# A change to a kernel

A Trainium2 kernel in raw Bass. Each change is traced through the code before it is run; then its result is given, and at the end why.

## The inputs

From the reference program:

~~~python
D_MODEL = 1024
BATCH = 1
SEQ = 1024
DEPTH = 2
QBLOCK = 128
WINDOW = 128
EPS = 1e-6
ROPE_THETA = 10000.0
MLA_HEADS = D_MODEL // 128
MLA_Q_RANK = D_MODEL // 4
MLA_KV_RANK = D_MODEL // 8
MLA_NOPE = 64
MLA_ROPE = 32
MLA_V = 64
SWA_HEADS = D_MODEL // 128
SWA_KV_HEADS = SWA_HEADS // 4
SWA_HEAD_DIM = 64
FOX_HEADS = D_MODEL // 64
FOX_HEAD_DIM = 64
FOX_WIDTH = FOX_HEADS * FOX_HEAD_DIM
FORGET_BIAS_INIT = 2.0
EVEN_WIDTH = MLA_HEADS * MLA_V + SWA_HEADS * SWA_HEAD_DIM
EVEN_SPLITS = (MLA_Q_RANK, MLA_KV_RANK, MLA_ROPE, SWA_HEADS * SWA_HEAD_DIM,
               SWA_KV_HEADS * SWA_HEAD_DIM, SWA_KV_HEADS * SWA_HEAD_DIM, EVEN_WIDTH)
ODD_SPLITS = (FOX_WIDTH, FOX_WIDTH, FOX_WIDTH, FOX_HEADS, FOX_WIDTH)
N_EVEN = (DEPTH + 1) // 2
N_ODD = DEPTH // 2
DEPTH_2 = 1
MIX_WIDTH = D_MODEL
MLSTM_WIDTH = D_MODEL // 2
MLSTM_HEADS = 4
MLSTM_HEAD_DIM = MLSTM_WIDTH // MLSTM_HEADS
CHUNK = 64
CONV_WIDTH = 4
POOL_WIDTH = MIX_WIDTH - MLSTM_WIDTH
MEM_LEN = 256
def setup_inputs(seed=0):
    out = dict(first_inputs(seed))
    for name, value in second_inputs(seed + 1).items():
        if name != "x":
            out[name + "_2"] = value
    return out
def setup_inputs(seed=0):
    import zlib
    import numpy as np
    out = dict(_drawn_inputs(seed))
    spreads = {}
    factors = {'e_g_in': 3.056,
     'e_g_q_a': 8.0,
     'e_g_kv_a': 8.0,
     'e_sinks': 36.514,
     'b_i_2': 64.0,
     'head_norm_g_2': 4.912,
     'router_bias_2': 2.912,
     'ln_moe_b_2': 2.853,
     'o_g_in': 8.0,
     'o_b_f': 5.364,
     'pool_scale_2': 3.677}
    for name, (base, spread) in spreads.items():
        noise = np.random.default_rng([zlib.crc32(name.encode()), seed]).standard_normal(out[name].shape)
        drawn = base * np.exp(spread * noise) if base else spread * noise
        out[name] = __import__('jax').numpy.asarray(drawn.astype(out[name].dtype))
    for name, factor in factors.items():
        out[name] = (out[name] * factor).astype(out[name].dtype)
    return out
~~~

## The kernel

This version passes the check below. Parts that the changes do not touch are left out, as marked.

~~~python
from contextlib import ExitStack
import concourse.bass as bass
from concourse import mybir
F32 = mybir.dt.float32
BF16 = mybir.dt.bfloat16
I32 = mybir.dt.int32
U32 = mybir.dt.uint32
ALU = mybir.AluOpType
ACT = mybir.ActivationFunctionType
AXX = mybir.AxisListType.X
MUL, ADD, SUB, MAX, MIN = ALU.mult, ALU.add, ALU.subtract, ALU.max, ALU.min
S = 1024
D = 1024
NT = 8
NK = 8
EPS = 1e-6
LN_EPS = 1e-5
ALPHA = 2.0 ** 0.25
# ... lines 19 to 36 left out
C_TI = 896
# ... lines 38 to 42 left out
KW = 256
class Event:
    def __init__(self, sem, base=0):
        self.sem, self.base, self.n = sem, base, 0
    def block(self, n):
        at = self.n
        self.n += n
        return at
    def again(self, n=0):
        at = self.block(n)
        return Event(self.sem, self.base + at)
# ... lines 54 to 60 left out
    def wait_ge(self, event, value):
        if value > self.seen.get(id(event), 0):
            self.eng.wait_ge(event.sem, event.base + value)
            self.seen[id(event)] = value
class Chain:
    def __init__(self, eng, sem):
        self.eng, self.sem, self.n = eng, sem, 0
# ... lines 68 to 70 left out
    def done(self):
        self.eng.wait_ge(self.sem, self.n)
def program(nc, x, positions, e_g_in, e_w_in, e_g_q_a, e_w_q_up, e_g_kv_a, e_w_kv_up, e_sinks, e_w_out,
# ... lines 74 to 78 left out
    with ctx:
        def event(name):
            return Event(ctx.enter_context(nc.semaphore(name)))
        vec, act, pe, pool, sync = nc.vector, nc.scalar, nc.tensor, nc.gpsimd, nc.sync
# ... lines 83 to 86 left out
        IDX = ctx.enter_context(nc.sbuf_tensor("slots", [128, 32], I32))
        PUT = ctx.enter_context(nc.sbuf_tensor("places", [128, 32], I32))
# ... lines 89 to 96 left out
        x5 = nc.dram_tensor("x5_scratch", (S + 384, D), F32).ap()
# ... lines 98 to 104 left out
        HT = area(32 * KW).rearrange("p (k s) -> p k s", k=8)
        OT = area(32 * KW).rearrange("p (k s) -> p k s", k=8)
        WR = [area(16 * KW) for _ in range(4)]
        X0 = top[0]
        XB = [area(4 * KW) for _ in range(3)]
        SCR = area(60 * KW)
        CST = area(C_N)
# ... lines 112 to 114 left out
        def scr(kb, words):
            return SCR[:, int(kb * KW):int(kb * KW) + words]
        def bank(b, n=1):
            return PS[:, 512 * b:512 * (b + n)]
# ... lines 119 to 156 left out
        turns = (0, 2, 3, 1)
# ... lines 158 to 167 left out
        V = Waits(vec)
        C = Waits(act)
        P = Waits(pe)
        G = Waits(pool)
        Y = Waits(sync)
        vs = Chain(vec, c_v.sem)
        cs = Chain(act, c_a.sem)
        gs = Chain(pool, event("pool_step").sem)
        sq_done, eps_done, pow_done = event("squares_summed"), event("variance"), event("root")
        xn_done, x_turned = event("tile_normed"), event("tile_turned")
        ht_a, ht_v = event("turned_out_by_act"), event("turned_out_by_dve")
        proj_done, res_done = event("projected"), event("added")
        d_x = [event(f"x_landed_{i}") for i in range(3)]
        d_sx = [event(f"x_stored_{i}") for i in range(3)]
        d_sn = [event(f"normed_stored_{i}") for i in range(2)]
        d_c = event("constants_landed")
        d_pos = event("positions_landed")
        d_g = event("gains_landed")
# ... lines 186 to 193 left out
        def load(dst, src, event):
            sync.dma_start(dst, src, allow_slow_non_contiguous=True).then_inc(event.sem, 16)
# ... lines 196 to 198 left out
        def root(y, v):
            return pool.tensor_tensor(y, v, mhalf[:, 0:v.shape[1]], ALU.pow)
# ... lines 201 to 204 left out
        XN = [scr(52, 1024), scr(56, 1024)]
# ... lines 206 to 339 left out
        def act_entry_squares(t):
            C.wait_ge(d_x[t % 3], 16 * (t // 3 + 1))
            C.wait_ge(x_turned, 2 * t - 2)
            act.activation(XN[t % 2], XB[t % 3], ACT.Square, scale=1.0 / 32.0,
                           accum_out=ent[t % 3][:, 0:1]).then_inc(sq_done.sem, 1)
        def act_entry():
            act_entry_squares(0)
            act_entry_squares(1)
            for i in range(NT + 2):
                if i >= 2:
# ... lines 350 to 354 left out
                    act.activation(cn[:, 256:384], lb[:, 256:384], ACT.Square, scale=128.0 ** -0.5,
                                   accum_out=s[:, 1:2]).then_inc(lat_sq.sem, 1)
# ... lines 357 to 510 left out
        class Pairs:
# ... lines 512 to 544 left out
            def turned(self, eng, key):
# ... lines 546 to 740 left out
        def act_mla_exponentials(s):
            n, a8 = 128 * (s % 8 + 1), at8[s % 6]
            for h in range(2):
# ... lines 744 to 747 left out
                act.activation(mla.weights(s, h)[:, 0:n], bank(2 * h, 2)[:, 0:n], ACT.Exp, bias=a8[:, h:h + 1],
                               accum_out=a8[:, 2 + h:3 + h]).then_inc(ex_done.sem, 1)
# ... lines 750 to 902 left out
        def act_swa():
# ... lines 904 to 906 left out
            for s in range(32 + 3):
                if s < 32:
# ... lines 909 to 911 left out
                    for h in range(2):
                        act.activation(sw3[:, h, lo:256], sw3[:, h, lo:256], ACT.Exp, bias=a8[:, h:h + 1],
                                       accum_out=a8[:, 4 + h:5 + h])
# ... lines 915 to 994 left out
        class Step:
            def __init__(self, sq):
                self.eps, self.pow, self.xn = eps_done.block(NT), pow_done.block(NT), xn_done.block(NT)
                self.sq = sq_done.block(NT) if sq else None
                self.turn, self.a, self.v = x_turned.block(2 * NT), ht_a.block(NT), ht_v.block(NT)
                self.proj, self.res = proj_done.block(NT), res_done.block(NT)
# ... lines 1001 to 1017 left out
        def act_out_squares(st, i, stored):
# ... lines 1019 to 1022 left out
            act.activation(XN[i % 2], XB[i % 3], ACT.Square, scale=1.0 / 32.0,
                           accum_out=ent[i % 3][:, 0:1]).then_inc(sq_done.sem, 1)
# ... lines 1025 to 1057 left out
            def bank(self, p, i):
                return bank((7 * (p - self.first) + i) % 4)
# ... lines 1060 to 1092 left out
        def pe_out_pairs(st, names, before, more=None, ahead=None, late={}, begun=0, behind=None, turned=None):
# ... lines 1094 to 1132 left out
        def act_pairs_rms(st, before, stored, made=0, ahead=None):
# ... lines 1134 to 1150 left out
        def act_pairs_ln(st, before, xb, ahead=None, between=None, behind=None):
# ... lines 1152 to 1201 left out
        def dve_pairs_rms(st, names, before, xb, gains, made=0):
# ... lines 1203 to 1241 left out
        def pool_pairs(st, names, before, xb, root_of, last=None):
# ... lines 1243 to 1296 left out
        def act_shares(i, dst, b, lo=0, hi=512):
            C.wait_ge(shares_made, i + 1)
            act.activation(dst[:, lo:hi], b[:, lo:hi], ACT.Copy).then_inc(shares_out.sem, 1)
# ... lines 1300 to 1306 left out
        def sp_out1():
# ... lines 1308 to 1311 left out
            for t in range(NT):
                Y.wait_ge(res_done, out1.res + t + 1)
                sync.dma_start(x1[128 * t:128 * t + 128, :], XB[t % 3]).then_inc(d_sx[t % 3].sem, 16)
                if t + 3 < NT:
                    Y.wait_ge(xn_done, out1.xn + t + 1)
# ... lines 1317 to 1335 left out
        NLK = tiled(XB[2][:, 0:128], 8)
# ... lines 1337 to 1467 left out
        def pe_fox_unit(unit, ks=range(8)):
# ... lines 1469 to 1476 left out
        def act_fox_unit(unit):
# ... lines 1478 to 1480 left out
            act.activation((QF, KF)[j][0][:, 512 * n:512 * n + 512], fox_bank(unit), ACT.Copy,
                           scale=(0.125, 1.0)[j]).then_inc(ring_a.sem, 1)
# ... lines 1483 to 1513 left out
        def act_quad_first(n):
# ... lines 1515 to 1518 left out
            act.activation(c11, bank(6 + 7 * n % 2), ACT.Copy, scale=f).then_inc(quad_a.sem, 1)
        def act_gate_tanh(q):
            for n in range(2):
                C.wait_ge(quad_v, 14 * q + (7, 5)[n])
                C.wait_ge(gates_done, 2 * q - 1 + n)
                act.activation(GX[n], OT[:, q, 512 * n:512 * n + 512], ACT.Tanh, scale=0.5).then_inc(tanh_done.sem, 1)
# ... lines 1525 to 1688 left out
        def act_fox_scores(u, blocks):
            p, g = u // 2, u % 2
            for b, h in blocks:
                if b < 4 * g:
# ... lines 1693 to 1695 left out
                    act.activation(sx(g, h, b, 0)[:, 0, :], fox_bank(("s", u, b, h)), ACT.Identity,
                                   bias=NLK[:, b, 2 * p + h:2 * p + h + 1]).then_inc(ring_a.sem, 1)
# ... lines 1698 to 1703 left out
        def act_fox():
# ... lines 1705 to 1709 left out
            act.activation(NLC[0:16, :], NLC[0:16, :], ACT.Ln, bias=1.0).then_inc(ff_exp.sem, 1)
# ... lines 1711 to 1713 left out
            for u in range(FOX_STEPS):
# ... lines 1715 to 1717 left out
                if u % 2:
                    C.wait_ge(vt_turned, u)
                    C.wait_ge(st_pv, u - 1)
                    act.activation(VF[:, 0:4, :], tiled(bank(4), 4), ACT.Copy).then_inc(vt_a.sem, 1)
                    C.wait_ge(vt_turned, u + 1)
                    act.activation(VF[:, 4:8, :], tiled(bank(5), 4), ACT.Copy).then_inc(vt_a.sem, 1)
# ... lines 1724 to 1803 left out
        def dve_fox():
# ... lines 1805 to 1825 left out
            vec.tensor_scalar(XB[2][:, 0:128], bank(5)[:, 0:128], -1.0, None, MUL).then_inc(lc_out.sem, 1)
# ... lines 1827 to 1893 left out
        def sp_out2():
# ... lines 1895 to 1897 left out
            for t in range(NT):
                Y.wait_ge(xn_done, out2.xn + t + 1)
                sync.dma_start(x2[128 * t:128 * t + 128, :], XN[t % 2]).then_inc(d_sn[t % 2].sem, 16)
# ... lines 1901 to 1914 left out
            def bank(self, key):
                i = self.of[key][0]
                if self.first is not None:
                    return bank(self.first if i == 0 else 6 + (i - 1) % 2)
                return bank(6 + i % 2)
# ... lines 1920 to 1950 left out
        PSC = stats(4)
# ... lines 1952 to 1975 left out
        order = mix_order(0)[:1] + [(("ig", 0), "v"), (("ig", 1), "v")] + mix_order(0)[1:] + [("so", "v")]
# ... lines 1977 to 2065 left out
        def act_mix_tanh(h, w):
            C.wait_ge(conv_done, 2 * h + w + 1)
            C.wait_ge(silu_done, 2 * h + w)
            act.activation(EX, CV[h % 2][w], ACT.Tanh, scale=0.5).then_inc(conv_exp.sem, 1)
        def act_mix_qk(h, w, n):
# ... lines 2071 to 2073 left out
            act.activation(zb[:, 3 + 512 * n:515 + 512 * n], mix.bank(("qk"[w], h, n)), ACT.Copy).then_inc(f_a.sem, 1)
        def act_mix_vo(h, t):
# ... lines 2076 to 2080 left out
            act.activation(VO[h % 2][:, t, 130:258], zb[:, 128:256], ACT.Tanh, scale=0.5).then_inc(f_a.sem, 1)
# ... lines 2082 to 2154 left out
        def act_mix_gates_1():
# ... lines 2156 to 2160 left out
            act.activation(EXg, EXg, ACT.Ln, bias=1.0).then_inc(gate_act.sem, 1)
# ... lines 2162 to 2282 left out
        def act_mix_turned(i):
            h, t = i // 8, i % 8
            C.wait_ge(hn_turned, i + 1)
            act.activation(OT[:, h, 128 * t:128 * t + 128], bank(4)[:, 0:128], ACT.Copy).then_inc(hn_out.sem, 1)
        def act_mixer():
# ... lines 2288 to 2305 left out
            for s in range(32 + 1):
                if s < 32:
                    h, t = s // 8, s % 8
                    C.wait_ge(em_mask, s + 1)
                    act.activation(EM[s % 4], EM[s % 4], ACT.Exp, bias=GC[:, t, h:h + 1]).then_inc(em_exp.sem, 1)
# ... lines 2311 to 2325 left out
        def dve_chunk(i):
# ... lines 2327 to 2352 left out
            vec.tensor_scalar(s[:, 10:11], s[:, 9:10], LN_EPS, None, ADD).then_inc(ch_eps.sem, 1)
# ... lines 2354 to 2394 left out
        def pool_mixer():
            for i in range(32):
                s = NUM[i % 5][:, 136:152]
                G.wait_ge(ch_eps, i + 1)
                root(s[:, 11:12], s[:, 10:11]).then_inc(ch_root.sem, 1)
# ... lines 2400 to 2417 left out
        def act_pools(s):
            for piece in POOLS.get(s, ()):
                if piece[0] == "u":
# ... lines 2421 to 2426 left out
                    act.activation(UP[1 - g % 2][:, 512 * n:512 * n + 512], mix.bank(piece), ACT.Copy).then_inc(f_a.sem, 1)
                else:
                    g = piece[1]
                    C.wait_ge(z_done, 24)
                    for n in range(2):
                        mix.made(C, ("pm", g, n))
                        act.activation(OT[:, 4 + g, 512 * n:512 * n + 512], mix.bank(("pm", g, n)), ACT.Identity,
                                       scale=PSC[:, g:g + 1]).then_inc(f_a.sem, 1)
# ... lines 2435 to 2455 left out
        lnst = [stats(18) for _ in range(3)]
        GN_L, BN_L = scr(44, 1024), scr(48, 1024)
        def dve_layer_stats(s, buf, eps=LN_EPS):
# ... lines 2459 to 2463 left out
            vec.tensor_scalar(s[:, 14:15], s[:, 13:14], eps, None, ADD).then_inc(eps_done.sem, 1)
        def sp_out_ln(st, src, *dst, late=None):
            for t in range(NT):
                if t == NT - 1 and late is not None:
                    late()
                Y.wait_ge(xn_done, st.xn + t + 1)
                for d in dst:
                    sync.dma_start(d[128 * t:128 * t + 128, :], XN[t % 2]).then_inc(d_sn[t % 2].sem, 16)
                if t + 3 < NT:
                    load_tile(src, t + 3, st)
        def dve_layer_norm(st, t, gains, stored, per):
            s, buf, xn = lnst[t % 3], XB[t % 3], XN[t % 2]
            V.wait_ge(d_g, gains)
            V.wait_ge(x_turned, st.turn + 2 * t - 2)
            if t >= 2:
                V.wait_ge(d_sn[t % 2], stored[t % 2] + per * (t // 2))
            vs(vec.scalar_tensor_tensor(xn, buf, s[:, 12:13], GN_L, SUB, MUL))
            V.wait_ge(pow_done, st.pow + t + 1)
            vs.done()
            if t == NT - 1:
                vec.scalar_tensor_tensor(xn[:, 0:512], xn[:, 0:512], s[:, 15:16], BN_L[:, 0:512], MUL,
                                         ADD).then_inc(xn_half.sem, 1)
                vec.scalar_tensor_tensor(xn[:, 512:1024], xn[:, 512:1024], s[:, 15:16], BN_L[:, 512:1024], MUL,
                                         ADD).then_inc(xn_done.sem, 1)
            else:
                vec.scalar_tensor_tensor(xn, xn, s[:, 15:16], BN_L, MUL, ADD).then_inc(xn_done.sem, 1)
        def dve_pairs_ln(st, names, before, gains, stored, per=16):
# ... lines 2491 to 2548 left out
        order = [(("k", j, c), "a") for j in range(2) for c in range(4)]
# ... lines 2550 to 2590 left out
        def act_cross_quad(n):
            C.wait_ge(qx_made, 7 * n + 1)
            act.activation(cross_places(n)[0], bank(7 * n % 4), ACT.Copy, scale=1.0 / 16.0).then_inc(qx_first.sem, 1)
# ... lines 2594 to 2661 left out
        def pe_cross():
# ... lines 2663 to 2679 left out
            for s in range(NT + 2):
                if s < NT:
                    P.wait_ge(xe_done, s - 1)
                    sc = bank(2 * (s % 2), 2)
                    for h in range(4):
                        for k in range(2):
                            m = mm(sc[:, 256 * h:256 * h + 256], OT[:, 2 * h + k, 128 * s:128 * s + 128], KX[:, 2 * h + k, :],
                                   k == 0, k == 1)
                    m.then_inc(xs_done.sem, 1)
                for c in CROSS_VALUES.get(s, ())[:2]:
# ... lines 2690 to 2696 left out
                for c in CROSS_VALUES.get(s, ())[2:]:
# ... lines 2698 to 2700 left out
        def pe_cross_values(g, c):
# ... lines 2702 to 2706 left out
            for k in range(2):
                m = mm(bank(6 + n % 2), VX[:, k, 128 * c:128 * c + 128], HT[:, 2 * (c // 2) + k, 512 * g:512 * g + 512],
                       k == 0, k == 1)
            m.then_inc(xv_done.sem, 1)
        def act_cross_values(g, c):
            if c % 2 == 0:
                C.wait_ge(xv_done, 8 * g + c + 1)
                act.activation(OT[:, c, 512 * g:512 * g + 512], bank(6), ACT.Copy).then_inc(ox_a.sem, 1)
        def dve_cross_values(g, c):
            if c % 2:
                V.wait_ge(xv_done, 8 * g + c + 1)
                vec.tensor_copy(OT[:, c, 512 * g:512 * g + 512], bank(7)).then_inc(ox_v.sem, 1)
        def act_cross_memory():
            for t in range(2):
                for half in range(2):
                    C.wait_ge(mem_turned, 2 * t + half + 1)
                    act.activation(MT[:, 4 * half:4 * half + 4, 128 * t:128 * t + 128], tiled(bank(4 + half), 4),
                                   ACT.Copy).then_inc(mem_a.sem, 1)
        def act_cross_keys(j, c):
            xu.made(C, ("k", j, c))
            act.activation(KX[:, 4 * j + c, :], xu.bank(("k", j, c))[:, 0:256], ACT.Copy).then_inc(f_a.sem, 1)
# ... lines 2728 to 2731 left out
        def act_cross():
# ... lines 2733 to 2739 left out
            for s in range(NT + 2):
                for c in CROSS_VALUES.get(s, ())[:2]:
                    act_cross_values(*c)
                if 1 <= s <= NT:
                    t = s - 1
                    C.wait_ge(px_turned, 2 * t + 1)
                    act.activation(HT[:, 0:4, 128 * t:128 * t + 128], tiled(bank(4), 4), ACT.Copy).then_inc(px_a.sem, 1)
                if s < NT:
# ... lines 2748 to 2750 left out
                    for h in range(4):
                        m = act.activation(PX[s % 2][:, 256 * h:256 * h + 256], sc[:, 256 * h:256 * h + 256], ACT.Exp,
                                           bias=e[:, h:h + 1], accum_out=e[:, 4 + h:5 + h])
                    m.then_inc(xe_done.sem, 1)
                for c in CROSS_VALUES.get(s, ())[2:]:
                    act_cross_values(*c)
        def dve_cross():
# ... lines 2758 to 2766 left out
            for s in range(NT + 2):
# ... lines 2768 to 2771 left out
                for c in CROSS_VALUES.get(s, ())[:2]:
                    dve_cross_values(*c)
                if 1 <= s <= NT:
                    t = s - 1
                    V.wait_ge(px_turned, 2 * t + 2)
                    vec.tensor_copy(HT[:, 4:8, 128 * t:128 * t + 128], tiled(bank(5), 4)).then_inc(px_v.sem, 1)
# ... lines 2778 to 2786 left out
                for c in CROSS_VALUES.get(s, ())[2:]:
# ... lines 2788 to 2790 left out
        g_out4 = d_g.block(32)
        x_out4 = x_block()
        s_out4 = [d.block(32 * 4) for d in d_sn]
        x4_stored = over(*d_sn)
        r_done = event("routed")
        out4_over = over(res_done, xn_done, ht_a, ht_v, x_turned, r_done) + out4.over
        RS = [OT[:, n, 0:512] for n in range(2)]
        RBs = scr(0.5, 16)
        IO = scr(0.5625, 128)
        d_r = d_aug[3].again()
        WD = [scr(24, 2048), scr(32, 2048)]
        d_d = [d.again() for d in d_aug[0:2]]
        def load_expert(e):
            buf = wgu[e]
            load_k(buf[:, :, 0:256], w_gate_2[0][ORDER[e]], d_w[turns[e % 4]])
            load_k(buf[:, :, 256:512], w_up_2[0][ORDER[e]], d_w[turns[e % 4]])
        def load_down(e):
            load_k(tiled(WD[e % 2], 2), w_down_2[0][ORDER[e]], d_d[e % 2])
        def sp_out4():
            Y.wait_ge(qx_made, 28)
            load_expert(0)
            load_expert(1)
# ... lines 2813 to 2815 left out
            load(GN_L, row(ln_x_g_2[0]), d_g)
            load(BN_L, row(ln_x_b_2[0]), d_g)
            for t in range(3):
                load_tile(x3, t, out4)
            load(WF[:, :, 0:16], router_w_2.rearrange("(k p) c -> p k c", p=128), d_r)
            load(RBs, row(router_bias_2), d_r)
            load(IO, cst[:, C_N:C_N + 128], d_r)
            def first_down():
                Y.wait_ge(out4.made, 28)
                load_down(0)
                load_down(1)
            sp_out_ln(out4, x3, x4, x5, late=first_down)
            load_expert(2)
            load_expert(3)
        def pe_route(t):
# ... lines 2831 to 2833 left out
            elif t == 5:
                pe_route_sum(0, range(4))
            elif t == 6:
# ... lines 2837 to 2839 left out
            elif t == 7:
# ... lines 2841 to 2849 left out
        def act_route_most():
            act_shares(5, RS[1], bank(7), 0, 384)
            C.wait_ge(r_done, 7)
            act.activation(SCO[:, 0:112], bank(6)[:, 0:112], ACT.Exp, scale=-1.0).then_inc(r_exp.sem, 1)
# ... lines 2854 to 2867 left out
        GSL, WHO = rt(32), rt(32)
# ... lines 2869 to 2876 left out
        flag_done, r_grow, r_gs, gs_done = event("flag_known"), event("slot_gate_row"), event("slot_gates_summed"), event("slot_gates_known")
        def v3(a, c):
            return a.rearrange("p (t c) -> p t c", c=c)
        def act_route():
            act_shares(6, RS[1], bank(4), 384, 512)
            C.wait_ge(r_done, NT)
            act.activation(SCO[:, 112:128], bank(5)[:, 112:128], ACT.Exp, scale=-1.0).then_inc(r_exp.sem, 1)
            C.wait_ge(r_lo, 1)
            act.activation(tiled(WHERE, 16)[:, :, 32:64], tiled(BLK, 16), ACT.Identity,
                           scale=CST[:, C_TI:C_TI + 1]).then_inc(r_lo.sem, 1)
# ... lines 2887 to 2904 left out
        def dve_route():
# ... lines 2906 to 2911 left out
            for i_ in range(2):
                vs(vec.tensor_scalar(HIC[:, 8 * i_:8 * i_ + 8], CST[:, C_TI:C_TI + 8], CST[:, C_TI:C_TI + 1], -float(S),
# ... lines 2914 to 3006 left out
            vec.tensor_scalar(IDX[:, :], WHO, float(S), float(S - 1), ADD, MIN).then_inc(r_index.sem, 1)
            vs(vec.scalar_tensor_tensor(GSL, WHO, 0.0, KIND, ALU.is_ge, MUL))
            vs.done()
            vec.scalar_tensor_tensor(PUT[:, :], WHO, float(S), GSL, ADD, ADD).then_inc(r_index.sem, 1)
# ... lines 3011 to 3020 left out
            vs(vec.tensor_scalar(GM, GM, 1.0 / ALPHA, None, MUL))
# ... lines 3022 to 3033 left out
        def dve_slot_gates():
# ... lines 3035 to 3046 left out
            vec.tensor_reduce(GSL, bank(6)[:, 0:96].rearrange("p (i c) -> p c i", c=32), AXX, ADD).then_inc(gs_done.sem, 1)
            V.wait_ge(gs_done, 1)
        GEX = [scr(40, 2 * NS), scr(41.5, 2 * NS)]
        HTs = [scr(43 + 1.5 * i, 2 * NS) for i in range(3)]
        YS = [scr(48, 1024), scr(52, 1024), scr(20, 1024)]
        OTf = [OT[:, k, :] for k in range(8)]
        XG = OTf[0:4]
        XT = [tiled(A[:, 12288 + 2048 * i:12288 + 2048 * i + 8 * NS], 8) for i in range(2)]
        d_xg = [event(f"rows_landed_{i}") for i in range(4)]
        d_put = event("rows_added_to_tokens")
        xg_turned, xt_a, xt_v = event("rows_turned"), event("rows_out_by_act"), event("rows_out_by_dve")
        gu_half, gu_done, ge_exp, ht_done = event("gate_projected"), event("up_projected"), event("gate_tanh"), event("hidden")
        dn_done, ys_a, ys_v = event("down_projected"), event("down_out_by_act"), event("down_out_by_dve")
        g_moe = d_g.block(32)
# ... lines 3061 to 3063 left out
        def column(i):
            e = ORDER[2 * (i // 3)]
            return (2 * e, 2 * (e + 4), 2 * e + 1)[i % 3]
        def gather(j):
            c = block_of(j)
            G.wait_ge(xg_turned, 2 * (j - 3))
# ... lines 3070 to 3075 stand in the diff
            meet(G, out4_over)
            G.wait_ge(r_index, 1)
# ... lines 3078 to 3107 stand in the diff
                P.wait_ge(xt_a, j)
                P.wait_ge(xt_v, j)
            turn_tile(XG[j % 4], xg_turned, turned_bank(j), turned_bank(j) + 1)
        def turned_bank(j):
            return 2 if j == 1 else 4
        def pe_moe_down(x):
# ... lines 3114 to 3120 stand in the diff
                    m = mm(bank((2, 6)[i % 2] + n), HTs[x % 3][:, NS * k:NS * k + 128], wd[:, k, 512 * n:512 * n + 512],
                           k == 0, k == 1)
                if n == 0 and x % 2 == 0 and x < 14:
                    pe_moe_turn(3 * (x // 2) + 4)
# ... lines 3125 to 3131 stand in the diff
                        for side in range(2):
                            m = mm(bank((2, 6)[i % 2] + n)[64 * side:64 * side + 64, :],
                                   HTs[(x - 1 + side) % 3][:, NS * k + 128:NS * k + 192],
                                   tiled(WD[side], 2)[:, k, 512 * n:512 * n + 512], k == 0, k == 1)
                m.then_inc(dn_done.sem, 1)
        def pe_moe():
# ... lines 3138 to 3142 left out
            for x in range(17):
                y = x // 2
                if x < 16:
# ... lines 3146 to 3155 left out
                    m.then_inc(gu_done.sem, 1)
                if x == 0:
                    pe_slot_gates()
                    P.wait_ge(gs_done, 1)
# ... lines 3160 to 3163 left out
        def moe_turned(eng, copy, j, k0, src, done):
            y = j // 3
            if j % 3 == 1:
                eng.wait_ge(gu_done, 2 * y)
                for side in range(2):
                    m = copy(XT[side][:, k0:k0 + 4, 128:192], tiled(src, 4)[:, :, 64 * side:64 * side + 64])
            else:
                x = 2 * y + j % 3 // 2
                eng.wait_ge(gu_done, x - 1)
                m = copy(XT[x % 2][:, k0:k0 + 4, 0:128], tiled(src, 4))
            m.then_inc(done.sem, 1)
        def act_moe_turned(j):
            C.wait_ge(xg_turned, 2 * j + 1)
            moe_turned(C, lambda dst, src: act.activation(dst, src, ACT.Copy), j, 0, bank(turned_bank(j)), xt_a)
# ... lines 3178 to 3183 left out
        def act_moe():
            meet(C, out4_over)
            C.wait_ge(r_index, 2)
            for j in range(2):
                act_moe_turned(j)
            for x in range(17):
                if x < 16:
# ... lines 3191 to 3205 stand in the diff
        def dve_moe():
            meet(V, out4_over)
            for j in range(2):
                dve_moe_turned(j)
            dve_slot_gates()
            for x in range(17):
                if x < 16:
                    ge = GEX[x % 2]
# ... lines 3214 to 3241 stand in the diff
            load(OT, x4.rearrange("(t p) c -> p t c", p=128), fb_x4)
            for e in range(16):
                Y.wait_ge(fb_y, 8 * (e - 1))
                wb = tiled(WR[e % 2], 8)
# ... lines 3246 to 3254 stand in the diff
                P.wait_ge(fb_w[e % 2], 48 * (e // 2 + 1))
                for t in range(NT):
# ... lines 3257 to 3263 stand in the diff
                    m.then_inc(fb_z.sem, 1)
                    P.wait_ge(fb_h, i + 1)
                    P.wait_ge(fb_tc, i - 1)
# ... lines 3267 to 3270 left out
                    P.wait_ge(fb_add, i - 1)
# ... lines 3272 to 3277 left out
        def act_all():
            for i in range(128):
                C.wait_ge(fb_z, i + 1)
                C.wait_ge(fb_t, i - 1)
                act.activation(HS[i % 2][:, 256:512], bank(6 + i % 2)[:, 0:256], ACT.Exp, scale=-1.0).then_inc(fb_x.sem, 1)
# ... lines 3283 to 3290 stand in the diff
                hs, zb = HS[i % 2], bank(6 + i % 2)
                V.wait_ge(fb_x, i + 1)
                vf(vec.tensor_scalar(hs[:, 256:512], hs[:, 256:512], 1.0, None, ADD))
                vf.done()
                vf(vec.reciprocal(hs[:, 256:512], hs[:, 256:512]))
                vf.done()
                vf(vec.scalar_tensor_tensor(hs[:, 0:256], hs[:, 256:512], gw3[:, t, e:e + 1], zb[:, 0:256], MUL, MUL))
                vf.done()
                vec.tensor_tensor(hs[:, 0:256], hs[:, 0:256], zb[:, 256:512], MUL).then_inc(fb_h.sem, 1)
                V.wait_ge(fb_y, i + 1)
# ... lines 3301 to 3357 stand in the diff
            sp_fox_first()
            sp_out1()
            sp_fox()
# ... lines 3361 to 3366 left out
        def pe_program():
# ... lines 3368 to 3377 left out
            pe_out_pairs(out3, ("out 3a", "out 3b"), mix_used, ahead=pe_cross_ahead,
                         late={(0, 1): pe_mix_last_30, (0, 3): pe_mix_last_31, (3, 0): lambda: P.wait_ge(hn_out, 32),
                               (3, 5): lambda: pe_cross_memory(0), (3, 6): lambda: pe_cross_memory(1)},
                         turned=lambda: P.wait_ge(mem_a, 4))
# ... lines 3382 to 3433 left out
        more = nc.values_load(FLG[0:1, 0:1], min_val=0, max_val=1)
        with nc.If(more == 1):
            sp_all()
# ... lines 3437 to 3450 stand in the diff
        'w_xo_2', 'ln_x_g_2', 'ln_x_b_2', 'router_w_2', 'router_bias_2', 'w_gate_2', 'w_up_2', 'w_down_2',
        'ln_moe_g_2', 'ln_moe_b_2']
def constants():
# ... lines 3454 to 3472 left out
def kernel(**inputs):
# ... lines 3474 to 3486 left out
    args.append(nc.dram_tensor("out_0_dram", (1, S, D), F32, kind="ExternalOutput").ap())
# ... lines 3488 to 3490 left out
~~~

## The check

Each version is built for the chip and then run in the instruction-level simulator with its race detector on. The run must end, and the outputs must be finite and agree with the reference within bounds. A version can fail by a data race, a semaphore race, a deadlock, NaN or inf, wrong values, a read of memory that it has not written, or a refusal by the build. The simulator fills memory that was never written with NaN and refuses most reads of bytes that still belong to an earlier tile.

## Change 1, to the kernel above

~~~diff
--- before.py
+++ after.py
@@ -3070,6 +3070,104 @@
             pool.indirect_dma_start(out=XG[j % 4], out_offset=None, in_=x4,
                                     in_offset=bass.IndirectOffsetOnAxis(ap=IDX[:, c:c + 1].bitcast(U32), axis=0)
                                     ).then_inc(d_xg[j % 4].sem, 16)
+        UNITS = NT + 6
+        mean_known, last_sq, last_gain = event("mean_known"), event("last_squares"), event("last_gained")
+        n_eps, n_pow, n_xn = eps_done.block(UNITS), pow_done.block(UNITS), xn_done.block(UNITS)
+        mean_known.block(UNITS)
+        last_sq.block(UNITS)
+        d_in = [d.again() for d in (*d_x, d_sn[0])]
+        d_out = [d_sn[1].again()] + [event(f"output_stored_{i}") for i in range(3)]
+        for d_ in d_xg:
+            d_.block(96)
+        d_base = [d.again() for d in d_xg] + [event(f"last_rows_landed_{i}") for i in range(2)]
+        FREE = [[WR[turns[i]][:, 1024 * k:1024 * k + 1024] for k in range(4)] for i in range(3)]
+        def unit_in(u):
+            if u < NT:
+                return FREE[1][u % 4 - 1] if u % 4 else scr(56, 1024)
+            return FREE[2][u - NT] if u < NT + 3 else OTf[u - NT - 3]
+        def unit_out(u):
+            return FREE[0][u % 4] if u < NT + 4 else FREE[u - NT - 3][3]
+        def unit_column(u):
+            return column(u - NT + 18)
+        def units_at(x, place):
+            return {(13, "turned"): (0, 1), (14, "gated"): (3,), (14, "turned"): (4,), (15, "gated"): (7,)}.get((x, place), ())
+        def units_behind(i):
+            return {18: (2,), 19: (5,), 20: (6,)}.get(i, ())
+        def load_unit(t):
+            load(unit_in(t), x5[128 * t:128 * t + 128, :], d_in[t % 4])
+        def store_unit(t):
+            Y.wait_ge(xn_done, n_xn + t + 1)
+            sync.dma_start(out[0][128 * t:128 * t + 128, :], unit_out(t)).then_inc(d_out[t % 4].sem, 16)
+        def act_unit(u):
+            a = lnst[u % 3]
+            if u < NT:
+                C.wait_ge(d_in[u % 4], 16 * (u // 4 + 1))
+            elif u < NT + 3:
+                C.wait_ge(d_base[u - NT], 16)
+            else:
+                C.wait_ge(ys_v, u - NT + 19)
+            C.wait_ge(xn_done, n_xn + u - 2)
+            C.wait_ge(last_sq, u)
+            act.activation(XB[2], unit_in(u), ACT.Copy, scale=-1.0 / D, accum_out=a[:, 1:2]).then_inc(mean_known.sem, 1)
+            C.wait_ge(mean_known, u + 1)
+            act.activation(XB[2], unit_in(u), ACT.Square, bias=a[:, 1:2], accum_out=a[:, 2:3]).then_inc(last_sq.sem, 1)
+        def dve_unit_gain(u):
+            a = lnst[u % 3]
+            V.wait_ge(d_g, g_moe + 32)
+            V.wait_ge(mean_known, u + 1)
+            if 4 <= u < NT + 4:
+                V.wait_ge(d_out[u % 4], 16 * (u // 4))
+            vec.scalar_tensor_tensor(unit_out(u), unit_in(u), a[:, 1:2], XB[0], ADD, MUL).then_inc(last_gain.sem, 1)
+            V.wait_ge(last_sq, u + 1)
+            vec.tensor_scalar(a[:, 3:4], a[:, 2:3], 1.0 / D, LN_EPS / ALPHA ** 2, MUL, ADD).then_inc(eps_done.sem, 1)
+        def dve_unit_out(u):
+            V.wait_ge(pow_done, n_pow + u + 1)
+            V.wait_ge(last_gain, u + 1)
+            vec.scalar_tensor_tensor(unit_out(u), unit_out(u), lnst[u % 3][:, 4:5], XB[1], MUL, ADD).then_inc(xn_done.sem, 1)
+        def dve_unit(u):
+            dve_unit_gain(u)
+            if u:
+                dve_unit_out(u - 1)
+        def dve_rows_added(i):
+            c, z = column(i), unit_in(i - 21 + NT + 3)
+            V.wait_ge(dn_done, i + 1)
+            V.wait_ge(d_base[i - 18], 16)
+            for h in range(2):
+                m = vec.scalar_tensor_tensor(z[:, 512 * h:512 * h + 512], bank((2, 6)[i % 2] + h), GSL[:, c:c + 1],
+                                             z[:, 512 * h:512 * h + 512], MUL, ADD)
+            m.then_inc(ys_v.sem, 1)
+        def pool_unit_root(u):
+            a = lnst[u % 3]
+            G.wait_ge(eps_done, n_eps + u + 1)
+            root(a[:, 4:5], a[:, 3:4]).then_inc(pow_done.sem, 1)
+        def pool_unit_rows(u):
+            c = unit_column(u)
+            if u < NT + 3:
+                G.wait_ge(gu_done, 15)
+            else:
+                G.wait_ge(xg_turned, 48)
+            pool.indirect_dma_start(out=unit_in(u), out_offset=None, in_=x5[0:S, :],
+                                    in_offset=bass.IndirectOffsetOnAxis(ap=IDX[:, c:c + 1].bitcast(U32), axis=0)
+                                    ).then_inc(d_base[u - NT].sem, 16)
+        def pool_unit_put(u):
+            c = unit_column(u)
+            if u < NT + 3:
+                for d in d_out:
+                    G.wait_ge(d, 32)
+            else:
+                G.wait_ge(d_put, 384)
+            G.wait_ge(xn_done, n_xn + u + 1)
+            pool.indirect_dma_start(out=out[0], out_offset=bass.IndirectOffsetOnAxis(
+                ap=PUT[:, c:c + 1].bitcast(U32), axis=0), in_=unit_out(u), in_offset=None,
+                bounds_check=S - 1, oob_is_err=False).then_inc(d_put.sem, 16)
+        def pool_put(i):
+            c = column(i)
+            G.wait_ge(ys_a, i + 1)
+            G.wait_ge(ys_v, i + 1)
+            G.wait_ge(d_put, 48 * (i // 3))
+            pool.indirect_dma_start(out=x5, out_offset=bass.IndirectOffsetOnAxis(
+                ap=PUT[:, c:c + 1].bitcast(U32), axis=0), in_=YS[i % 3], in_offset=None,
+                compute_op=ADD).then_inc(d_put.sem, 16)
         def pool_moe():
             for d, n in x4_stored:
                 G.wait_ge(d, n)
@@ -3078,30 +3176,61 @@
             for j in range(4):
                 gather(j)
             G.wait_ge(r_index, 2)
-            for y in range(8):
+            for y in range(7):
                 for j in range(3 * y + 4, min(3 * y + 7, 24)):
                     gather(j)
-                for i in range(3 * y, 3 * y + 3):
-                    c = column(i)
-                    G.wait_ge(ys_a, i + 1)
-                    G.wait_ge(ys_v, i + 1)
-                    G.wait_ge(d_put, 48 * y)
-                    pool.indirect_dma_start(out=x5, out_offset=bass.IndirectOffsetOnAxis(
-                        ap=PUT[:, c:c + 1].bitcast(U32), axis=0), in_=YS[i % 3], in_offset=None,
-                        bounds_check=1407, oob_is_err=False, compute_op=ADD).then_inc(d_put.sem, 16)
+                if y < 6:
+                    for i in range(3 * y, 3 * y + 3):
+                        pool_put(i)
+            pool_unit_root(0)
+            pool_unit_root(1)
+            pool_put(18)
+            for u in (2, 3, 4):
+                pool_unit_root(u)
+            pool_put(19)
+            pool_unit_root(5)
+            pool_put(20)
+            pool_unit_root(6)
+            G.wait_ge(d_put, 336)
+            for u in (8, 11, 9, 12, 10, 13):
+                pool_unit_rows(u)
+            pool_unit_root(7)
+            pool_unit_root(8)
+            pool_unit_root(9)
+            pool_unit_put(8)
+            pool_unit_root(10)
+            pool_unit_put(9)
+            pool_unit_put(10)
+            pool_unit_root(11)
+            pool_unit_root(12)
+            pool_unit_put(11)
+            pool_unit_root(13)
+            pool_unit_put(12)
+            pool_unit_put(13)
         def sp_moe():
             meet(Y, out4_over)
             for d, n in x4_stored:
                 Y.wait_ge(d, n)
             load(XB[0], row(ln_moe_g_2[0]), d_g)
             load(XB[1], row(ln_moe_b_2[0]), d_g)
-            for x in range(1, 16):
+            for x in range(1, 13):
                 Y.wait_ge(gu_done, x)
-                if x + 3 < 16:
-                    load_expert(x + 3)
-                if x + 1 < 16:
-                    Y.wait_ge(dn_done, 3 * ((x - 1) // 2 + 1))
-                    load_down(x + 1)
+                load_expert(x + 3)
+                Y.wait_ge(dn_done, 3 * ((x - 1) // 2 + 1))
+                load_down(x + 1)
+            Y.wait_ge(d_put, 288)
+            load_unit(0)
+            Y.wait_ge(gu_done, 14)
+            for t in (1, 2, 3):
+                load_unit(t)
+            for t in range(4):
+                store_unit(t)
+                load_unit(t + 4)
+            Y.wait_ge(dn_done, 21)
+            load_down(14)
+            load_down(15)
+            for t in range(4, NT):
+                store_unit(t)
         def pe_moe_turn(j):
             P.wait_ge(d_xg[j % 4], 16 * (j // 4 + 1))
             if j != 1:
@@ -3114,7 +3243,7 @@
             wd, i = tiled(WD[x % 2], 2), 3 * (x // 2) + x % 2
             P.wait_ge(ht_done, x + 1)
             P.wait_ge(d_d[x % 2], 16 * (x // 2 + 1))
-            P.wait_ge(ys_a, i - 1)
+            P.wait_ge(ys_a, min(i - 1, 21))
             P.wait_ge(ys_v, i - 1)
             for n in range(2):
                 for k in range(2):
@@ -3125,7 +3254,7 @@
             m.then_inc(dn_done.sem, 1)
             if x % 2:
                 i += 1
-                P.wait_ge(ys_a, i - 1)
+                P.wait_ge(ys_a, min(i - 1, 21))
                 P.wait_ge(ys_v, i - 1)
                 for n in range(2):
                     for k in range(2):
@@ -3191,15 +3320,24 @@
                     C.wait_ge(gu_half, x + 1)
                     C.wait_ge(ht_done, x - 1)
                     act.activation(GEX[x % 2], bank(0)[:, 0:2 * NS], ACT.Tanh, scale=0.5).then_inc(ge_exp.sem, 1)
+                for u in units_at(x, "gated"):
+                    act_unit(u)
                 for j in moe_turns(x):
                     act_moe_turned(j)
+                for u in units_at(x, "turned"):
+                    act_unit(u)
                 for i in moe_downs(x):
-                    c = column(i)
-                    C.wait_ge(dn_done, i + 1)
-                    C.wait_ge(gs_done, 1)
-                    C.wait_ge(d_put, 48 * ((i - 3) // 3 + 1))
-                    act.activation(YS[i % 3][:, 0:512], bank((2, 6)[i % 2]), ACT.Identity,
-                                   scale=GSL[:, c:c + 1]).then_inc(ys_a.sem, 1)
+                    if i < 21:
+                        c = column(i)
+                        C.wait_ge(dn_done, i + 1)
+                        C.wait_ge(gs_done, 1)
+                        C.wait_ge(d_put, 48 * ((i - 3) // 3 + 1))
+                        act.activation(YS[i % 3][:, 0:512], bank((2, 6)[i % 2]), ACT.Identity,
+                                       scale=GSL[:, c:c + 1]).then_inc(ys_a.sem, 1)
+                    for u in units_behind(i):
+                        act_unit(u)
+            for u in range(NT, UNITS):
+                act_unit(u)
         def dve_moe_turned(j):
             V.wait_ge(xg_turned, 2 * j + 2)
             moe_turned(V, vec.tensor_copy, j, 4, bank(turned_bank(j) + 1), xt_v)
@@ -3214,28 +3352,50 @@
                     V.wait_ge(ge_exp, x + 1)
                     vs(vec.scalar_tensor_tensor(ge, ge, 1.0, bank(0)[:, 0:2 * NS], ADD, MUL))
                     vs.done()
+                    for u in units_at(x, "gated"):
+                        dve_unit(u)
                     V.wait_ge(gu_done, x + 1)
                     V.wait_ge(dn_done, 3 * ((x - 3) // 2 + 1))
                     vec.scalar_tensor_tensor(HTs[x % 3], ge, 0.5, bank(1)[:, 0:2 * NS], MUL, MUL).then_inc(ht_done.sem, 1)
                 for j in moe_turns(x):
                     dve_moe_turned(j)
+                for u in units_at(x, "turned"):
+                    dve_unit(u)
                 for i in moe_downs(x):
-                    c = column(i)
-                    V.wait_ge(dn_done, i + 1)
-                    V.wait_ge(d_put, 48 * ((i - 3) // 3 + 1))
-                    vec.tensor_scalar(YS[i % 3][:, 512:1024], bank((3, 7)[i % 2]), GSL[:, c:c + 1], None, MUL).then_inc(ys_v.sem, 1)
+                    if i < 21:
+                        c = column(i)
+                        V.wait_ge(dn_done, i + 1)
+                        V.wait_ge(d_put, 48 * ((i - 3) // 3 + 1))
+                        vec.tensor_scalar(YS[i % 3][:, 512:1024], bank((3, 7)[i % 2]), GSL[:, c:c + 1], None, MUL).then_inc(ys_v.sem, 1)
+                    for u in units_behind(i):
+                        dve_unit(u)
+                if x == 15:
+                    dve_unit(8)
+                    dve_rows_added(21)
+                    dve_unit(9)
+                    dve_unit(10)
+            dve_rows_added(22)
+            dve_rows_added(23)
+            dve_unit(11)
+            dve_unit(12)
+            dve_unit(13)
+            dve_unit_out(13)
         fb_w = [d.again() for d in d_w[0:2]]
         for d_, n_ in ((xg_turned, 48), (xt_a, 24), (ht_done, 16), (dn_done, 24), (ge_exp, 16)):
             d_.block(n_)
         fb_z, fb_h, fb_t, fb_tc, fb_y, fb_add, fb_x = (
             e.again() for e in (proj_done, ht_done, xg_turned, xt_a, dn_done, res_done, ge_exp))
+        fb_mean, fb_sq, fb_eps, fb_pow, fb_xn = (e.again() for e in (mean_known, last_sq, eps_done, pow_done, xn_done))
         fb_end, fb_st, fb_step, fb_x4 = event("all_summed"), event("all_stored"), event("all_step"), event("all_tokens_landed")
         vf = Chain(vec, fb_step.sem)
         gw3 = v3(GWt, 16)
         HS = [scr(40 + 2 * i, 512) for i in range(2)]
         HF = [scr(44 + 2 * i, 256) for i in range(2)]
         def sp_all():
-            Y.wait_ge(d_put, 384)
+            Y.wait_ge(d_put, 432)
+            for d in d_out:
+                Y.wait_ge(d, 32)
+            Y.wait_ge(xn_done, n_xn + UNITS)
             Y.wait_ge(xg_turned, 48)
             Y.wait_ge(gu_done, 16)
             Y.wait_ge(dn_done, 24)
@@ -3246,9 +3406,9 @@
                 load_k(wb[:, :, 0:256], w_gate_2[0][e], fb_w[e % 2])
                 load_k(wb[:, :, 256:512], w_up_2[0][e], fb_w[e % 2])
                 load_k(tiled(WD[e % 2], 2), w_down_2[0][e], fb_w[e % 2])
-            Y.wait_ge(fb_end, 1)
             for t in range(NT):
-                sync.dma_start(x5[128 * t:128 * t + 128, :], OT[:, t, :]).then_inc(fb_st.sem, 16)
+                Y.wait_ge(fb_xn, t + 1)
+                sync.dma_start(out[0][128 * t:128 * t + 128, :], HT[:, t, :]).then_inc(fb_st.sem, 16)
         def pe_all():
             for e in range(16):
                 wb, wd = tiled(WR[e % 2], 8), tiled(WD[e % 2], 2)
@@ -3257,7 +3417,7 @@
                     i = 8 * e + t
                     P.wait_ge(fb_h, i - 1)
                     if i == 0:
-                        P.wait_ge(ys_a, 24)
+                        P.wait_ge(ys_a, 21)
                         P.wait_ge(ys_v, 24)
                     for k in range(NK):
                         m = mm(bank(6 + i % 2), HT[:, k, 128 * t:128 * t + 128], wb[:, k, :], k == 0, k == 7)
@@ -3283,8 +3443,18 @@
                 C.wait_ge(fb_t, i + 1)
                 C.wait_ge(fb_y, i - 1)
                 act.activation(HF[i % 2], bank(4 + i % 2)[:, 0:256], ACT.Copy).then_inc(fb_tc.sem, 1)
+            C.wait_ge(fb_add, 128)
+            for t in range(NT):
+                C.wait_ge(fb_xn, t)
+                C.wait_ge(fb_sq, t)
+                act.activation(XB[2], OTf[t], ACT.Copy, scale=-1.0 / D, accum_out=lnst[0][:, 1:2]).then_inc(fb_mean.sem, 1)
+                C.wait_ge(fb_mean, t + 1)
+                act.activation(XB[2], OTf[t], ACT.Square, bias=lnst[0][:, 1:2], accum_out=lnst[0][:, 2:3]).then_inc(fb_sq.sem, 1)
+        def pool_all():
+            for t in range(NT):
+                G.wait_ge(fb_eps, t + 1)
+                root(lnst[0][:, 4:5], lnst[0][:, 3:4]).then_inc(fb_pow.sem, 1)
         def dve_all():
-            V.wait_ge(d_put, 384)
             V.wait_ge(fb_x4, 16)
             for i in range(128):
                 e, t = i // 8, i % 8
@@ -3301,57 +3471,24 @@
                 V.wait_ge(fb_add, i)
                 vec.tensor_tensor(OT[:, t, :], OT[:, t, :], bank(2 * (i % 2), 2), ADD).then_inc(fb_add.sem, 1)
             V.wait_ge(fb_add, 128)
+            for t in range(NT):
+                a, o = lnst[0], HT[:, t, :]
+                V.wait_ge(fb_mean, t + 1)
+                vf(vec.scalar_tensor_tensor(o, OTf[t], a[:, 1:2], XB[0], ADD, MUL))
+                V.wait_ge(fb_sq, t + 1)
+                vec.tensor_scalar(a[:, 3:4], a[:, 2:3], 1.0 / D, LN_EPS / ALPHA ** 2, MUL, ADD).then_inc(fb_eps.sem, 1)
+                V.wait_ge(fb_pow, t + 1)
+                vf.done()
+                vec.scalar_tensor_tensor(o, o, a[:, 4:5], XB[1], MUL, ADD).then_inc(fb_xn.sem, 1)
+            V.wait_ge(fb_xn, NT)
             vec.memset(GSL, 0.0).then_inc(fb_end.sem, 1)
         def all_end(eng):
             eng.wait_ge(fb_end, 1)
             eng.wait_ge(fb_st, 16 * NT)
-        mean_known, last_sq, last_gain = event("mean_known"), event("last_squares"), event("last_gained")
-        fin = Step(False)
-        d_fin = [event(f"sum_landed_{t}") for t in range(NT)]
-        d_out = event("output_stored")
-        LAST = [HT[:, t, :] for t in range(NT)]
         def sp_last():
-            Y.wait_ge(d_put, 384)
-            Y.wait_ge(xg_turned, 48)
-            Y.wait_ge(gu_done, 16)
-            for t in range(NT):
-                load(OTf[t], x5[128 * t:128 * t + 128, :], d_fin[t])
-            for t in range(NT):
-                Y.wait_ge(xn_done, fin.xn + t + 1)
-                sync.dma_start(out[0][128 * t:128 * t + 128, :], LAST[t]).then_inc(d_out.sem, 16)
-            Y.wait_ge(d_out, 16 * NT)
-        def pool_last():
-            for t in range(NT):
-                s = lnst[t % 3]
-                G.wait_ge(eps_done, fin.eps + t + 1)
-                root(s[:, 4:5], s[:, 3:4]).then_inc(pow_done.sem, 1)
-        def act_last():
-            for t in range(NT):
-                s = lnst[t % 3]
-                C.wait_ge(d_fin[t], 16)
-                C.wait_ge(xn_done, fin.xn + t - 2)
-                C.wait_ge(last_sq, t - 1)
-                cs(act.activation(YS[2 * t % 3], OTf[t], ACT.Copy, accum_out=s[:, 0:1]))
-                cs.done()
-                act.activation(s[:, 1:2], s[:, 0:1], ACT.Copy, scale=-1.0 / D).then_inc(mean_known.sem, 1)
-                C.wait_ge(mean_known, t + 1)
-                act.activation(YS[(2 * t + 1) % 3], OTf[t], ACT.Square, bias=s[:, 1:2], accum_out=s[:, 2:3]).then_inc(last_sq.sem, 1)
-        def dve_last_out(t):
-            s = lnst[t % 3]
-            V.wait_ge(pow_done, fin.pow + t + 1)
-            V.wait_ge(last_gain, t + 1)
-            vec.scalar_tensor_tensor(LAST[t], LAST[t], s[:, 4:5], XB[1], MUL, ADD).then_inc(xn_done.sem, 1)
-        def dve_last():
-            V.wait_ge(d_g, g_moe + 32)
-            for t in range(NT):
-                s = lnst[t % 3]
-                V.wait_ge(mean_known, t + 1)
-                vec.scalar_tensor_tensor(LAST[t], OTf[t], s[:, 1:2], XB[0], ADD, MUL).then_inc(last_gain.sem, 1)
-                V.wait_ge(last_sq, t + 1)
-                vec.tensor_scalar(s[:, 3:4], s[:, 2:3], 1.0 / D, LN_EPS / ALPHA ** 2, MUL, ADD).then_inc(eps_done.sem, 1)
-                if t >= 1:
-                    dve_last_out(t - 1)
-            dve_last_out(NT - 1)
+            for d in d_out:
+                Y.wait_ge(d, 32)
+            Y.wait_ge(d_put, 432)
         def sp_program():
             sp_entry()
             sp_window()
@@ -3437,14 +3574,12 @@
             pe_all()
             act_all()
             dve_all()
+            pool_all()
             for eng in (V, C, P, G, Y):
                 all_end(eng)
         for eng in (V, C, P, G, Y):
             eng.behind_branch()
-        pool_last()
         sp_last()
-        act_last()
-        dve_last()
 _INS = ['x', 'positions', 'e_g_in', 'e_w_in', 'e_g_q_a', 'e_w_q_up', 'e_g_kv_a', 'e_w_kv_up', 'e_sinks', 'e_w_out',
         'o_g_in', 'o_w_in', 'o_b_f', 'o_w_out', 'g_final', 'mem_2', 'w_in_2', 'b_i_2', 'b_f_2', 'conv_qk_2',
         'head_norm_g_2', 'pool_w_2', 'pool_scale_2', 'w_mix_out_2', 'ln_mix_g_2', 'ln_mix_b_2', 'w_xq_2', 'w_xkv_2',
~~~

### Trace

1. The diff, in its order:
- New unit helpers. `UNITS` = 14. Inputs are scr(56), WR slices and OTf[0..2]; outputs are WR slices. They use `mean_known`, `last_sq`, `last_gain`, `d_in`, `d_out`, `d_base`, and blocks of eps/pow/xn.
- `pool_put` loses its `bounds_check` and `oob_is_err` arguments. Puts 0..20 add into x5; the last six indirect puts write `out[0]`.
- `pool_moe`: y runs to 6, then roots, row gathers and puts.
- `sp_moe`: expert loads for x = 1..12, then unit loads and stores, with `load_down(14)` and `load_down(15)` late.
- `pe_moe_down`: the `ys_a` waits are capped at 21.
- `act_moe`, `dve_moe`: units are interleaved, and downs 21..23 go through `dve_rows_added`.
- The fallback normalises and stores `out` itself; the old last phase is removed.

2. WR slots. Expert e uses WR[turns[e % 4]]: 12→WR0, 13→WR2, 14→WR3, 15→WR1. `FREE` is WR0, WR2, WR3, so expert 15 keeps WR1. Does anything overwrite live weights? `load_unit(1)` writes FREE[1] after `gu_done` 14, when expert 13 is projected. Units 8..10 are gathered into FREE[2] after `G.wait_ge(gu_done, 15)`. VectorE writes FREE[0] only after its own wait for `gu_done` 14 at x = 13. All three are covered.

3. Reuse of inputs. `load_unit(4)` overwrites scr(56) after `xn_done` of unit 0. That output follows VectorE's wait on `last_sq` and `last_gain`, so both readers are finished. Units 5, 6 and 7 reuse FREE[1][0..2] in the same way. Units 11..13 use OTf[0..2], which are XG[0..2]; `G.wait_ge(xg_turned, 48)` covers all 24 turns at two each.

4. Reuse of outputs. u = 4 waits for d_out[0] ≥ 16, u = 8 for 32, u = 11 for d_out[3] ≥ 32. u = 12 and 13 use FREE[1][3] and FREE[2][3], fresh after `gu_done` 16. Statistics: `act_unit(u)` waits for `xn_done` n_xn + u - 2, the output of unit u - 3, the last user of lnst[u % 3]. XB[2] is written twice per unit with `mean_known` and `last_sq` waits between. No overlap is left.

5. Counts. Each d_xg receives 6 gathers, 96, which matches `d_.block(96)`. The last old gather on each (j = 20, 21, 22, 23) is turned before the new use by the `gu_done` 15 or `xg_turned` 48 wait. d_put: 21 puts give 336, three more 384, three more 432. Each d_out gets two stores, 32. `d_d` gets eight loads each. The numbers agree.

6. Could the new schedule lock? `moe_downs` and `moe_turns` are left out, but the names fit down 18 at x = 13, downs 19 and 20 at x = 14. Units 0 and 1 need d_put 288, which is puts 0..17, and `gu_done` 14; neither needs a later unit. Pool takes roots 0 and 1, then put 18, whose copies follow unit 1 on both engines. `dve_unit(2)` needs pow 1 only. In the middle, put 19 precedes root 5; copy 19 precedes unit 5. `load_down(14)` follows `store_unit(3)`, which needs `dve_unit(4)` at x = 14 and nothing from down 14. At the end, unit 8's output needs root 8, before `pool_unit_put(8)`; root 11 follows put 10, which needs the output of unit 10 inside `dve_unit(11)`; root 13 needs put 11, whose output came in `dve_unit(12)`. No cycle appears.

7. PSUM. Down i = 23 uses banks 6 and 7, last read for i = 21 by VectorE. With `ys_a` capped at 21, is the read covered? `P.wait_ge(ys_v, 22)` is the increment of `dve_rows_added(21)`, which read both halves. i = 22 uses banks 2 and 3 after `ys_a` and `ys_v` 21. Closed.

8. Arithmetic. `Copy` with scale -1/D and an accumulator yields -mean, since the Trainium skill ("ScalarE activation tables") says the accumulator adds the function's fp32 results. Square with that bias sums the squared deviations. Tokens of columns 18..20 are gathered from x5 after 336, complete unless they also occur in 21..23. Those receive the last addition in OTf and overwrite `out` after d_put 384. Within a triple, the old code ran three accumulating puts unordered, so it relied on disjoint rows; the final puts rely on the same. Values hold.

9. Now x5 itself. `Y.wait_ge(d_put, 288)` lets `load_unit(0)` read x5[0:128]. `pool_put(18)` writes x5 at the rows in PUT. Does put 18 wait for the load? Its waits are `ys_a` 19, `ys_v` 19 and d_put 288. ScalarE's copy 18 follows act_unit(1), and act_unit(0) waited on d_in[0], so load 0 is in fact ordered before put 18. Load 1 is ordered likewise.

10. The same question for units 2 and 3. `load_unit(2)` and `load_unit(3)` go out after `gu_done` 14. Put 18 needs copies that precede `act_unit(2)`, so neither load's completion is known to Pool. `load_unit(4)` to `load_unit(7)` read x5[512:1024] after `xn_done` of units 0..3, while puts 18, 19 and 20 may be running. Load 7 waits for the output of unit 3 and has no wait for d_put 336. Real entries of PUT are token rows below S across all tiles, so an accumulating put and a plain load can touch the same DRAM rows with no semaphore between them.

11. Does the value survive? Tokens of those puts are later replaced in `out` by units 8..10, so a torn row does no numerical harm. The access pair stays unordered. The Trainium skill on DMA ("Two DMAs through the same engine are not ordered") says only a completion semaphore orders a write and a read, and none stands here.

12. Weighing. Slots, counts, banks and wait cycles close. What remains is the read of x5 tiles 2..7 beside puts 18..20. It is harmless to the numbers but a conflict in DRAM if the detector follows the rows of an indirect DMA. The old code's row disjointness within a triple, with 384 spare rows for empty slots, suggests collisions there matter. The forecast is a data race on x5, with a real chance that the detector does not follow indirect rows and the version passes.

Verdict before the run: it fails with a data race (chance of passing: 46 in 100).

### Result

The version failed with a data race.

~~~text
RaceCondition: Single-core race (core 0)
WRITE(x5_scratch) without proper synchronization with prior op READ(x5_scratch) that updates x_landed_2 to 176, but this WRITE only waited on x_landed_2 >= 160. Both are SDMA packets (numbered per (queue, engine) ring, over the whole run, in the order their producers registered them): prior is packets on HWDGE queue of SP (qSPDynamicHW) engines 0,1,2,3,4,5,6,7,8,9,10,11,12,13,14,15 (#236 on engine 0); current is packet #42 on SWDGE queue 0 (qPoolDynamic) engine 0: different DMA queues, and nothing but a waited semaphore orders packets across queues. Remedy: wait the earlier DMA's semaphore bef [cut]
Prior Instruction I-451 :  SP DMACopy out=[dt.float32@arena_set+25600:[[52920, 128], [1, 1024]]] in=[dt.float32@x5_scratch_set+262144:[[1024, 128], [1, 1024]]] queue=qSPDynamicHW mode=Copy oob_is_err=True cce_op=AluOpType.bypass single_packet=False ant_dge_precooked=True  update:S[x_landed_2]+=16
Current Instruction I-17167 :  PL DMACopy out=[dt.float32@x5_scratch_set:[[1024, 1408], [1, 1024]]] in=[dt.float32@arena_set+48128:[[52920, 128], [1, 1024]], dt.uint32@places_set+20:[[32, 128], [1, 1]], R[Pool_last_index_17165]] queue=qPoolDynamic mode=Copy oob_is_err=True cce_op=AluOpType.add single_packet=False ant_dge_precooked=False  update:S[rows_added_to_tokens]+=16
~~~

## Trying a fix

Step 10 found it: x_landed_2 rising from 160 to 176 is `load_unit(2)` reading x5 from row 256, and the write is put 18. Puts 18 to 20 need all eight tile loads landed; Pool must serve roots 2 to 4 first, because `load_unit(7)` follows unit 3's output.

~~~diff
--- before.py
+++ after.py
@@ -3185,7 +3185,9 @@
             pool_unit_root(0)
             pool_unit_root(1)
-            pool_put(18)
             for u in (2, 3, 4):
                 pool_unit_root(u)
+            for d in d_in:
+                G.wait_ge(d, 32)
+            pool_put(18)
             pool_put(19)
             pool_unit_root(5)
~~~

Each `d_in` counts two loads, so 32 proves that tiles 0 to 7 were read before puts 18 to 20 write. Load 7 needs unit 3's output inside `dve_unit(4)`, whose root 3 now precedes the wait; copies 18 to 20 need only `d_put` 288, so no cycle appears. Left-out `moe_downs` placement and a second race hidden behind this one are the remaining risks. Chance of passing: 82 in 100.

The patched version passed the check.

The run confirms that `G.wait_ge(d, 32)` over `d_in` closes the race and locks nothing; the patched version was not run on a chip. It cures the fault, giving up overlap of puts 18 to 20, and of what Pool issues behind them, such as root 5, with the loads. "roots 2 to 4 first" is too wide: unit 3's output needs root 3, not root 4. "need only `d_put` 288" is false: those copies also wait on `dn_done`.

## Why change 1 failed

Between DMAs on different queues, only a waited completion semaphore orders one's read before the other's write, as the message and the Trainium skill on DMA say. Before the change the old `sp_last` read x5 after `d_put` 384, when no put remained.

By the code only the checker objects: a torn read of a put's row stays in `out` only until the unit put of that column rewrites it, after all the plain stores; not run.

The trace in hindsight. Step 10 decided it: put 18 needs only copies that precede `act_unit(2)`, so the loads of tiles 2 and 3 are unknown to Pool. Steps 10 and 12 draw the pairs too wide: Pool takes roots 2, 3 and 4 before put 19 and root 5 before put 20, and each root waits for its unit's squares, so loads 2 to 4 are finished before put 19 and load 5 before put 20. The pair that the message names is not touched by this. Steps 6, 9 and 10 rest on the left-out `moe_downs` for where down 18 stands; the patched version's pass agrees with step 6 that no wait locks.

Step 12 left open whether the detector follows indirect rows. The message gives the put's target as all 1408 rows of x5, which does not settle it. Step 12's remark that the spare rows suggest collisions matter was a guess and is not needed. Step 11's claim of no numerical harm agrees with the code, but no run shows it.

To carry over. When plain loads of a DRAM tensor are moved ahead of the last indirect puts into it from another queue, check that the putting engine waits, directly or through another engine's wait, for every such load's completion.
